# A change to a kernel

A Trainium2 kernel in Tile. Each change is traced through the code before it is run; then its result is given, and at the end why.

## The inputs

From the reference program:

~~~python
D_MODEL = 1024
BATCH = 1
SEQ = 128
DEPTH = 1
DEC_BATCH = 1
DEC_SEQ = 2048
PAST_LEN = 128
GRID_W = 64
N_MIXERS = 2
HGRN_EXPAND = 128
HGRN_HEADS = D_MODEL // HGRN_EXPAND
HGRN_DK = HGRN_EXPAND
HGRN_DV = D_MODEL // HGRN_HEADS
CHUNK = 32
N_HGRN = (DEPTH + N_MIXERS - 1) // N_MIXERS
N_CONV = DEPTH // N_MIXERS
CONV_W = 3
D_FF = 2816
N_MOD = 6
EPS = 1e-6
kernel_name = "hybrid_hgrn2_shortconv_dit_step"
_drawn_inputs = setup_inputs
def setup_inputs(seed: int = 0) -> dict:
    key = jax.random.key(seed)
    ks = jax.random.split(key, 22)
    hk = HGRN_HEADS * HGRN_DK
    hv = HGRN_HEADS * HGRN_DV
    def nrm(k, shape, scale):
        return jax.random.normal(k, shape, jnp.float32) * scale
    return {
        "x_prompt": nrm(ks[0], (BATCH, SEQ, D_MODEL), 1.0),
        "x_sample": nrm(ks[1], (DEC_BATCH, DEC_SEQ, D_MODEL), 1.0),
        "state_hgrn": nrm(ks[2], (DEC_BATCH, N_HGRN, 2, HGRN_HEADS, HGRN_DK, HGRN_DV), 0.5),
        "c": nrm(ks[3], (DEC_BATCH, D_MODEL), 1.0),
        "c_ctx": nrm(ks[4], (D_MODEL,), 1.0),
        "ada_w": nrm(ks[5], (DEPTH, D_MODEL, N_MOD * D_MODEL), 0.5 * D_MODEL ** -0.5),
        "ada_b": nrm(ks[6], (DEPTH, N_MOD * D_MODEL), 0.02),
        "norm_mix_w": 1.0 + nrm(ks[7], (DEPTH, D_MODEL), 0.05),
        "norm_ffn_w": 1.0 + nrm(ks[8], (DEPTH, D_MODEL), 0.05),
        "hgrn_w_in": nrm(ks[9], (N_HGRN, D_MODEL, 3 * hk + 2 * hv), D_MODEL ** -0.5),
        "hgrn_lower_bounds": nrm(ks[10], (2, N_HGRN + 1, hk), 0.1),
        "hgrn_gnorm_w": 1.0 + nrm(ks[11], (N_HGRN, HGRN_DV), 0.05),
        "hgrn_w_out": nrm(ks[12], (N_HGRN, hv, D_MODEL), hv ** -0.5),
        "sconv_w_in": nrm(ks[13], (N_CONV, D_MODEL, 3 * D_MODEL), D_MODEL ** -0.5),
        "sconv_conv_w": nrm(ks[14], (N_CONV, CONV_W, D_MODEL), CONV_W ** -0.5),
        "sconv_conv_b": nrm(ks[15], (N_CONV, D_MODEL), 0.01),
        "sconv_w_out": nrm(ks[16], (N_CONV, D_MODEL, D_MODEL), D_MODEL ** -0.5),
        "ffn_w_up": nrm(ks[17], (DEPTH, D_MODEL, 2 * D_FF), D_MODEL ** -0.5),
        "ffn_conv_w": nrm(ks[18], (DEPTH, CONV_W, D_FF), CONV_W ** -0.5),
        "ffn_conv_b": nrm(ks[19], (DEPTH, D_FF), 0.01),
        "ffn_w_down": nrm(ks[20], (DEPTH, D_FF, D_MODEL), D_FF ** -0.5),
        "final_norm_w": 1.0 + nrm(ks[21], (D_MODEL,), 0.05),
    }
def setup_inputs(seed=0):
    import zlib
    import numpy as np
    out = dict(_drawn_inputs(seed))
    spreads = {}
    factors = {'state_hgrn': 8.0, 'norm_ffn_w': 4.145, 'hgrn_gnorm_w': 5.545, 'ffn_conv_b': 26.512}
    for name, (base, spread) in spreads.items():
        noise = np.random.default_rng([zlib.crc32(name.encode()), seed]).standard_normal(out[name].shape)
        drawn = base * np.exp(spread * noise) if base else spread * noise
        out[name] = __import__('jax').numpy.asarray(drawn.astype(out[name].dtype))
    for name, factor in factors.items():
        out[name] = (out[name] * factor).astype(out[name].dtype)
    return out
~~~

## The kernel

This version passes the check below. Parts that the changes do not touch are left out, as marked.

~~~python
import bisect
import math
from contextlib import ExitStack
import concourse.bass as bass
import concourse.tile as tile
from concourse import mybir
from concourse.masks import make_identity
from concourse._compat import with_exitstack
F32 = mybir.dt.float32
F16 = mybir.dt.float16
U32 = mybir.dt.uint32
AF = mybir.ActivationFunctionType
ALU = mybir.AluOpType
PSUM = bass.MemoryType.PSUM
DRAM = bass.MemoryType.DRAM
P = 128
D = 1024
KT = D // P
HEADS = 8
NLAT = 2048
NCTX = 128
NTOK = NLAT + NCTX
NCB = 22
ROW = 64
EPS = 1e-6
WS = 64.0
IWS = 1.0 / WS
PIECES = [(0, 512), (512, 512), (1024, 512), (1536, 512), (2048, 128)]
CTX = 4
PV_ADAB = 0
PV_NM = 48
PV_NF = 56
PV_FW = 64
PV_LB = 72
PV_GN = 104
PV_CW = 105
PV_CB = 171
PV_C = 193
PV_N = 209
class Probe:
    def __init__(self, born, size):
        self.born = self.last = born
        self.size = size
    def __getitem__(self, _):
        return self
    def __getattr__(self, name):
        if name.startswith("__"):
            raise AttributeError(name)
        return lambda *a, **k: self
class Count:
    def __init__(self, clock):
        self.clock = clock
    def __getattr__(self, name):
        if name.startswith("__"):
            raise AttributeError(name)
        def op(*args, **kw):
            self.clock[0] += 1
            todo = [*args, *kw.values()]
            while todo:
                t = todo.pop()
                if isinstance(t, Probe):
                    t.last = self.clock[0]
                elif isinstance(t, (list, tuple)):
                    todo.extend(t)
        return op
class Counts:
    def __init__(self, clock):
        self.vector = self.scalar = self.tensor = self.gpsimd = self.sync = Count(clock)
CONST = {"I32", "I16", "ones", "mh", "pv", "gw64", "cws", "mod", "wmod", "g64"}
BASE = 16512
GRAIN = 512
TINY = 32
ARENA = 415 * 512
TINIES = 3 * 1024
NEVER = 1 << 60
AGE = 400
TRIES = 60
def nbytes(shape, dt):
    return math.prod(shape[1:]) * (2 if dt == F16 else 4)
def place(tiles, far):
    at = [0] * len(tiles)
    for grain, lo, hi, some in (
            (TINY, 0, TINIES, [i for i, t in enumerate(tiles) if t.size <= 256]),
            (GRAIN, TINIES, ARENA, [i for i, t in enumerate(tiles) if t.size > 256])):
        slots = (hi - lo) // grain
        size = lambda i: -(-tiles[i].size // grain)
        age = lambda i: tiles[i].last - tiles[i].born
        some.sort(key=lambda i: (age(i) < NEVER // 2, size(i) != 11, age(i) <= AGE,
                                 -min(size(i), 16), tiles[i].born))
        tries = 0
        while True:
            lives = [[] for _ in range(slots)]
            bad = None
            for i in some:
                t, n = tiles[i], size(i)
                packed = age(i) > AGE or n == 11
                room = []
                for lv in lives:
                    j = bisect.bisect(lv, (t.born, 0))
                    before = t.born - lv[j - 1][1] + 1 if j else NEVER
                    after = lv[j][0] - t.last + 1 if j < len(lv) else NEVER
                    room.append(min(before, after, far))
                best, where = 0, -1
                for st in (1 if n < 2 or n > 8 else 2 if n < 3 else 4, 1):
                    for s in range(0, slots - n + 1, st):
                        if room[s] > best:
                            g = min(room[s : s + n])
                            if g > best:
                                best, where = g, s
                                if packed or g == far:
                                    break
                    if where >= 0:
                        break
                if where < 0:
                    bad = i
                    break
                for lv in lives[where : where + n]:
                    bisect.insort(lv, (t.born, t.last))
                at[i] = lo + where * grain
            if bad is None:
                break
            tries += 1
            if tries > TRIES:
                return None
            some.remove(bad)
            some.insert(0, bad)
    return at
@with_exitstack
def backbone_kernel(ctx: ExitStack, tc: tile.TileContext, **io):
    nc = tc.nc
    ps = ctx.enter_context(tc.tile_pool(name="ps", bufs=4, space=PSUM))
    dr = ctx.enter_context(tc.tile_pool(name="dr", bufs=1, space=DRAM))
    clock = [0]
    tiles = []
    keep = []
    def probe(shape, dt, tag):
        tiles.append(Probe(clock[0], nbytes(shape, dt)))
        if tag in CONST:
            tiles[-1].born = 0
            keep.append(tiles[-1])
        return tiles[-1]
    def no_probe(shape, *_):
        return Probe(0, 0)
    stages(Counts(clock), probe, no_probe, no_probe, **io)
    for t in keep:
        t.last = NEVER
    at = next(a for a in (place(tiles, far) for far in (600, 300, 200, 100, 50, 20)) if a)
    arena = ctx.enter_context(nc.sbuf_tensor([P, ARENA // 4], F32))
    base = int(arena.addr) if hasattr(arena, "addr") else BASE
    uid = [0, 0]
    def tl(shape, dt, tag):
        uid[0] += 1
        assert nbytes(shape, dt) == tiles[uid[0] - 1].size
        return nc.alloc_sbuf_tensor_at(f"{tag}_{uid[0]}", shape, dt,
                                       offset=base + at[uid[0] - 1])[:]
    def pt(shape, tag, dt=F32):
        uid[1] += 1
        return ps.tile(shape, dt, tag=tag, name=f"{tag}_p{uid[1]}", bufs=4)
    def drt(shape, dt, tag):
        return dr.tile(shape, dt, tag=tag, name=tag)
    stages(nc, tl, pt, drt, **io)
def stages(nc, tl, pt, drt, xT, adaH, adaT, pvec, w_in, w_out, w_up, w_down, state, yT, st_out):
    V = nc.vector
    A = nc.scalar
    T = nc.tensor
    G = nc.gpsimd
    rt = tl
    def eight(group, shape, dt):
        return lambda k: tl(shape, dt, "x8")
    I32 = tl([P, P], F32, "I32")
    if not isinstance(I32, Probe):
        make_identity(nc, I32)
    I16 = tl([P, P], F16, "I16")
# ... lines 174 to 185 left out
        G.affine_select(out=mk[sl, 0], in_=mk[sl, 0], compare_op=ALU.is_ge, fill=0.0,
                        base=0, pattern=[[1, 64]], channel_multiplier=-1)
        G.affine_select(out=mk[sl, 1], in_=mk[sl, 1], compare_op=ALU.is_ge, fill=0.0,
                        base=0, pattern=[[-1, 64]], channel_multiplier=1)
# ... lines 190 to 199 left out
    for i in range(2):
        V.tensor_tensor(lbx[:, :, i], lbv[:, :, i], lbm, ALU.subtract)
    A.activation(lbx, lbx, AF.Exp)
    V.tensor_tensor(lbm, lbx[:, :, 0], lbx[:, :, 1], ALU.add)
    V.reciprocal(lbm, lbm)
    V.tensor_tensor(lbm, lbm, lbx[:, :, 0], ALU.mult)
    c0 = tl([P, 2, 8], F32, "c0")
    c1 = tl([P, 2, 8], F32, "c1")
    V.tensor_scalar(c0, lbm, 0.5, 0.5, ALU.mult, ALU.add)
    V.tensor_scalar(c1, lbm, -0.5, 0.5, ALU.mult, ALU.add)
    A.activation(cst, pv[:, PV_C : PV_C + 16].rearrange("p (s k) -> p s k", s=2), AF.Silu)
    gw64 = tl([P, 1], F32, "gw64")
    V.tensor_scalar_mul(gw64, pv[:, PV_GN : PV_GN + 1], WS)
    cws = tl([P, 66], F32, "cws")
    V.tensor_scalar_mul(cws, pv[:, PV_CW : PV_CW + 66], IWS)
    mod = tl([P, 48, 2], F32, "mod")
    def ada_add(j0, j1, acc):
        V.tensor_tensor(
            mod[:, j0:j1], acc,
            pv[:, PV_ADAB + j0 : PV_ADAB + j1].unsqueeze(2).to_broadcast([P, j1 - j0, 2]),
            ALU.add)
    def broadcast_c():
        out = []
        for i in range(2):
            t = rt([P, D], F32, "wp")
            for j in range(2):
                dg = rt([P, 4, P], F32, "sg")
                V.tensor_tensor(dg, I32.unsqueeze(1).to_broadcast([P, 4, P]),
                                cst[:, i, 4 * j : 4 * j + 4].unsqueeze(2)
                                .to_broadcast([P, 4, P]), ALU.mult)
                A.activation(t[:, j * 512 : (j + 1) * 512], spread(dg, 512, "sc"), AF.Copy)
            out.append(t)
        return out
    def ada_half(i, j0):
        pr = pt([2, 512], "pj")
        for k in range(KT):
            raw = rt([P, 512], F32, ("op", "qb", "kvb")[k % 3])
# ... lines 237 to 241 left out
        row = rt([2, 512], F32, "SB")
        A.activation(row, pr, AF.Copy)
        pc = pt([P, 4, 2], "sc")
        for k in range(4):
            T.transpose(pc[:, k], row[:, k * P : (k + 1) * P], I32[:2, :2])
        ada_add(j0, j0 + 4, pc)
        yield
    def ada_one(j, tag="wr"):
        raw = rt([P, D], F32, tag)
        i = j - 4 if j < 8 else j - 12
        nc.sync.dma_start(raw, adaT[i * P : (i + 1) * P, :])
        for s in range(2):
            junk = rt([P, D], F16, "og" if tag == "wr" else "SB")
            V.scalar_tensor_tensor(junk, raw, 1.0, cs[s], ALU.mult, ALU.mult,
                                   accum_out=mod[:, j, s : s + 1])
    wmod = tl([P, 2, 8, 2], F32, "wmod")
    def norm_scale(i, col, chunk, k0=0, k1=KT):
        V.scalar_tensor_tensor(
            wmod[:, i, k0:k1], mod[:, 8 * chunk + k0 : 8 * chunk + k1], 1.0,
            pv[:, col + k0 : col + k1].unsqueeze(2).to_broadcast([P, k1 - k0, 2]),
            ALU.add, ALU.mult)
    def rstd_diag(pss, n, tag):
        nb = n // P
        r = tl([P, 4], F32, "rs")
        V.tensor_scalar(r[:, :nb], pss[:, :nb], 1.0 / D, EPS, ALU.mult, ALU.add)
        r2 = tl([P, 4], F32, "rs2")
        G.tensor_tensor(r2[:, :nb], r[:, :nb], mh[:, :nb], ALU.pow)
        dg = rt([P, 4, P], F32, tag)
        V.tensor_tensor(dg[:, :nb], I32.unsqueeze(1).to_broadcast([P, nb, P]),
                        r2[:, :nb].unsqueeze(2).to_broadcast([P, nb, P]), ALU.mult)
        return dg
    def spread(dg, n, bank):
        bc = pt([P, 512], bank)
        for j in range(n // P):
            T.matmul(bc[:, j * P : (j + 1) * P], ones, dg[:, j], start=True, stop=True)
        return bc
    def norm(xs, n, tags, dtag, eng, finish, bank="sc"):
        acc = rt([P, 512], F32, tags[2])
        A.activation(acc[:, :n], xs[0][:, :n], AF.Square)
        for k in range(1, KT):
            sq = rt([P, 512], F32, tags[k % 2])
            A.activation(sq[:, :n], xs[k][:, :n], AF.Square)
            eng.tensor_tensor(acc[:, :n], acc[:, :n], sq[:, :n], ALU.add)
        yield
        pss = pt([P, 4], bank)
        for j in range(n // P):
            T.matmul(pss[:, j : j + 1], acc[:, j * P : (j + 1) * P], ones[:, 0:1],
                     start=True, stop=True)
        dg = rstd_diag(pss, n, dtag)
        yield
        finish(spread(dg, n, bank))
    norms = []
    def begin(g):
        next(g)
        norms.append(g)
    def tick():
        for g in list(norms):
            if next(g, 0) == 0:
                norms.remove(g)
    def modulated(xs, bc, n, i, chunk, s, alloc, ttag, ks=range(KT), pool=()):
        hs = []
        for k in ks:
            t = rt([P, 512], F32, ttag[k % len(ttag)])
            V.scalar_tensor_tensor(t[:, :n], xs[k][:, :n], wmod[:, i, k, s : s + 1],
                                   bc[:, :n], ALU.mult, ALU.mult)
# ... lines 307 to 309 left out
            if k in pool:
                A.activation(t[:, :n], t[:, :n], AF.Identity, bias=sh)
                G.tensor_tensor(h[:, 1, :], t[:, :n], h[:, 0, :], ALU.subtract)
            else:
                V.scalar_tensor_tensor(h[:, 1, :], t[:, :n], sh, h[:, 0, :],
                                       ALU.add, ALU.subtract)
            hs.append(h)
        return hs
    def load_w(src, dsthi, dstlo, scale=WS):
        raw = rt([P, D], F32, "wr")
        nc.sync.dma_start(raw, src)
        r3 = raw.rearrange("p (k c) -> p k c", c=P)
        if isinstance(scale, float):
            A.activation(dsthi, r3, AF.Copy, scale=scale)
        else:
            A.activation(dsthi, r3, AF.Identity, scale=scale)
        V.scalar_tensor_tensor(dstlo, r3, scale, dsthi, ALU.mult, ALU.subtract)
    def mm3(out, whl, hhl, n, first, last):
        T.matmul(out, whl[0], hhl[:, 0, :n], start=first, stop=False)
        T.matmul(out, whl[0], hhl[:, 1, :n], start=False, stop=False)
        T.matmul(out, whl[1], hhl[:, 0, :n], start=False, stop=last)
    H = {}
    XS = {}
    def load_x(p):
        t0, n = PIECES[p]
        XS[p] = []
        if p == CTX:
            xc = rt([P, KT, n], F32, "wr")
            get = lambda k: xc[:, k]
        else:
            get = eight(("even", "odd", "lv", "lv")[p], [P, 512], F32)
        for k in range(KT):
            x = get(k)
            nc.sync.dma_start(x[:, :n], xT[k * P : (k + 1) * P, t0 : t0 + n])
            XS[p].append(x)
    POOL = [(), (), (2, 4, 6), (2, 4, 6), (2, 4, 6)]
    def norm1_out(p, bc, ks=range(KT)):
        n = PIECES[p][1]
        def alloc(k):
            if n == 512:
                return tl([P, 2, 512], F16, "H")
            return tl([P, 2, n], F16, "Hc")
        H.setdefault(p, []).extend(
            modulated(XS[p], bc, n, 0, 0, int(p == CTX), alloc,
                      ["SB", "oT", "SB", "og"] if POOL[p] else ["SB"], ks,
                      pool=POOL[p]))
    def norm1(p, eng):
        begin(norm(XS[p], PIECES[p][1], SQ3, "o16", eng, lambda bc: norm1_out(p, bc)))
    SQ = ["o16", "oT", "og", "SB"]
    SQ3 = ["o16", "oT", "og"]
    def blk(t):
        return t.rearrange("p (b h c) -> p b h c", h=2, c=32)
    def half(t):
        return t.rearrange("p (b h c) -> p b h c", h=2, c=64)
    def qtr(t):
        return t.rearrange("p (b h g c) -> p b h g c", h=2, g=2, c=32)
    PC = {}
    spill = {}
    WT = {}
    def head_qf(hd, i):
        w = rt([P, 2, KT, P], F16, "wp")
        load_w(w_in[hd, i], w[:, 0], w[:, 1])
        WT.setdefault(hd, ([], []))[0].append(w)
    def head_vg(hd):
        wvg = WT[hd][1]
        wvg.extend(rt([P, KT, 2 * P], F16, "wp") for _ in range(2))
        for i in range(2):
            load_w(w_in[hd, 3 + i], wvg[0][:, :, i * P : (i + 1) * P],
                   wvg[1][:, :, i * P : (i + 1) * P])
    def head_weights(hd):
        for i in range(3):
            head_qf(hd, i)
        head_vg(hd)
    def qf_mm(hd, p, i, pj, ks):
        n = PIECES[p][1]
        w = WT[hd][0][i]
        for k in ks:
            mm3(pj[:, :n], (w[:, 0, k], w[:, 1, k]), H[p][k], n, k == 0, k == KT - 1)
    def qf_out(hd, p, i, pj):
        n = PIECES[p][1]
        small = n != 512
# ... lines 391 to 400 left out
        A.activation(ft, ft, AF.Identity, bias=c0[:, d, hd : hd + 1],
                     scale=c1[:, d, hd : hd + 1])
    def project_qf(hd, p, i):
        pj = pt([P, 512], "pj")
        qf_mm(hd, p, i, pj, range(KT))
        qf_out(hd, p, i, pj)
# ... lines 407 to 457 left out
    def unit1a(hd, p, u):
# ... lines 459 to 467 left out
        W = rt([P, 2, 256], F32, "W")
# ... lines 469 to 489 left out
            def bc32(t, g):
                return t[:, :nb, :, g].to_broadcast([P, nb, 2, 32])
# ... lines 492 to 546 left out
    def unit2(hd, p, u):
# ... lines 548 to 571 left out
        SF = un["SF"] = st["SF"]
# ... lines 573 to 625 left out
    def turn(hd, p):
        nb = PIECES[p][1] // P
        n = nb * P
        o16 = PC[hd, p]["o16"]
        pT = pt([P, 2, 512], "sc", F16)
        for i in range(2):
            for j in range(nb):
                c = slice(j * P, (j + 1) * P)
                T.transpose(pT[:, i, c], o16[:, i, c], I16)
        oT = rt([P, 2, 512], F16, "oT")
        A.activation(oT[:, :, :n], pT[:, :, :n], AF.Copy)
        sp = drt([P, 2, n], F16, f"sp{hd}_{p}")
        nc.sync.dma_start(sp, oT[:, :, :n])
        spill[hd, p] = sp
    def back(hd, p):
        st = PC[hd, p]
        if p == CTX - 1:
            SB = rt([P, 4, P], F32, "SB")
# ... lines 644 to 649 left out
        for j in range(3, -1, -1):
            dst = SB[:, j - 1] if j > 0 else (SBn[:, 3] if p > 0 else None)
            if dst is not None:
                V.scalar_tensor_tensor(dst, SB[:, j], D128[:, j], kvb[:, j * P : (j + 1) * P],
                                       ALU.mult, ALU.add)
    def back_out(hd, p):
        st = PC[hd, p]
        op, qb, SB = st["op"], st["qb"], st["SB"]
        po = pt([P, 512], "sc")
        for j in range(3, -1, -1):
            c = slice(j * P, (j + 1) * P)
            T.matmul(po[:, c], qb[:, c], SB[:, j], start=True, stop=True)
        V.tensor_tensor(op, po, op, ALU.add)
        norm_gate(hd, p)
    def scan_steps(hd):
# ... lines 665 to 691 left out
    NSEG = 8
    before, mid, after = {}, {}, {}
    for hd in range(HEADS):
        for i, lists in enumerate(scan_steps(hd)):
            for todo, items in zip((before, mid, after), lists):
                todo.setdefault(hd * NSEG + i, []).extend(items)
    def run(items):
        for f, *args in items:
            f(*args)
    a0, a1, a2 = (ada_half(i, j0) for i, j0 in enumerate((8, 0, 12)))
    bcs = []
    next(a0), next(a0)
    load_x(0)
    g0 = norm(XS[0], 512, SQ3, "o16", V, bcs.append)
    cs = broadcast_c()
    next(a0)
    norm_scale(0, PV_NM, 1, 0, 4)
    next(g0)
    next(a1)
    next(g0)
    next(a1)
    next(g0, 0)
    next(a1)
    for i in range(3):
        head_qf(0, i)
    norm1_out(0, bcs[0], range(4))
    pj0 = [pt([P, 512], "pj") for _ in range(3)]
    for k in range(4):
        for i in range(3):
            qf_mm(0, 0, i, pj0[i], (k,))
        if k == 1:
            for j in range(4, 8):
                ada_one(j, "wp")
            ada_add(4, 8, mod[:, 4:8])
            next(a2), next(a2), next(a2)
            norm_scale(0, PV_NM, 1, 4, 8)
    norm1_out(0, bcs[0], range(4, KT))
# ... lines 729 to 739 left out
    for hd in range(HEADS):
        for p in range(CTX):
            for part in range(2):
                i = hd * NSEG + 2 * p + part
                run(before[i])
                if i < 2:
                    tick()
                else:
                    project_qf(hd, p, 2 * part)
                    tick()
                run(mid.get(i, []))
                if part == 1:
                    project_vg(hd, p)
                elif i > 0:
                    project_qf(hd, p, 1)
                if (p, part) == (3, 1):
                    for i3 in range(3):
                        project_qf(hd, CTX, i3)
# ... lines 758 to 761 left out
                if i in (1, 3, 5):
                    if i == 3:
                        load_x(3)
                    norm1((i + 3) // 2, V)
                if hd > 0 and nada[0] < 48:
                    ada_one(nada[0])
                    nada[0] += 1
    ada_add(16, 48, mod[:, 16:48])
    norm_scale(1, PV_NF, 4)
    g64 = tl([P, 2, 8, 2], F32, "g64")
    for i, chunk in enumerate((2, 5)):
        V.tensor_scalar_mul(g64[:, i], mod[:, 8 * chunk : 8 * chunk + 8], IWS)
    Z7 = ("B11", "B21", "B22", "T1", "T2", "T3", "T4")
    HN = 256
    X = {}
    TT = {}
    OG = {}
    xsp = {}
    def load_res(p):
        t0, n = PIECES[p]
        X[p] = tl([P, KT, n], F32, "X")
        for m in range(KT):
            nc.sync.dma_start(X[p][:, m], xT[m * P : (m + 1) * P, t0 : t0 + n])
    def load_og(p, heads):
        n = PIECES[p][1]
        for k in heads:
            t = tl([P, 2, n], F16, "og2")
            nc.sync.dma_start(t, spill[k, p])
            OG[p, k] = t
    wo = []
    def load_wo(m):
        w = tl([P, 2, KT, P], F16, "wo")
        load_w(w_out[m], w[:, 0], w[:, 1], gw64)
        wo.append(w)
    def project(p, heads, ms=range(KT)):
        n = PIECES[p][1]
        s = int(p == CTX)
        for m in ms:
            pj = pt([P, 512], "pj")
            for k in heads:
                mm3(pj[:, :n], (wo[m][:, 0, k], wo[m][:, 1, k]), OG[p, k], n,
                    k == heads[0], k == heads[-1])
            x = X[p][:, m]
            V.scalar_tensor_tensor(x, pj[:, :n], g64[:, 0, m, s : s + 1], x, ALU.mult, ALU.add)
    def keep(p):
        n = PIECES[p][1]
        xsp[p] = drt([P, KT, n], F32, f"xsp{p}")
        for i in range(0, KT, 2):
            nc.sync.dma_start(xsp[p][:, i : i + 2], X[p][:, i : i + 2])
    def split(dst, src, scale=None):
        A.activation(dst[0], src, AF.Copy)
        V.tensor_tensor(dst[1], src, dst[0], ALU.subtract)
    def operands(p, x):
        TT[p] = {}
        def half2(z, src):
            t = TT[p][z] = tl([P, 2, 4, HN], F16, "T")
            split((t[:, 0], t[:, 1]), src)
        b11, b12, b21, b22 = (x[:, 4 * k : 4 * k + 4, HN * j : HN * j + HN]
                              for k in range(2) for j in range(2))
        half2("B11", b11)
# ... lines 822 to 824 left out
        eng = G if p > 1 else V
        eng.tensor_tensor(b11, b12, b11, ALU.subtract)
        eng.tensor_tensor(b12, b22, b12, ALU.subtract)
        eng.tensor_tensor(b22, b22, b11, ALU.subtract)
        eng.tensor_tensor(b21, b21, b22, ALU.subtract)
        yield
        half2("T1", b11)
# ... lines 832 to 836 left out
        half2("T4", b21)
    def norm2(p):
        x = X[p]
        n = PIECES[p][1]
        s = int(p == CTX)
        keep(p)
        def finish(bc):
            for k in range(KT):
                V.scalar_tensor_tensor(x[:, k], x[:, k], wmod[:, 1, k, s : s + 1], bc[:, :n],
                                       ALU.mult, ALU.mult)
                A.activation(x[:, k], x[:, k], AF.Identity, bias=mod[:, 24 + k, s : s + 1])
                if k == 3:
                    yield
            yield
            if p == CTX:
                TT[p] = tl([P, 2, KT, n], F16, "T")
                split((TT[p][:, 0], TT[p][:, 1]), x)
            else:
                yield from operands(p, x)
        def steps():
            bc = []
            yield from norm([x[:, k] for k in range(KT)], n, ["s", "s", "s"], "s", V, bc.append)
            yield from finish(bc[0])
        begin(steps())
    USP = {}
    def quad(cb, i):
        w = {}
        WQ[cb, i] = w
        def part(z, src):
            t = w[z] = tl([P, 2, 512], F16, "w7")
            A.activation(t[:, 0], src, AF.Copy, scale=WS)
            V.scalar_tensor_tensor(t[:, 1], src, WS, t[:, 0], ALU.mult, ALU.subtract)
        raw = []
        for j in range(2):
            raw.append(tl([P, D], F32, "r"))
            nc.sync.dma_start(raw[j], w_up[cb + j, i])
        yield
        a11, a12, a21, a22 = (raw[j][:, 512 * k : 512 * k + 512]
                              for j in range(2) for k in range(2))
        s1, s2, s3, s4 = (tl([P, 512], F32, "s") for _ in range(4))
        G.tensor_tensor(s1, a21, a22, ALU.add)
        G.tensor_tensor(s2, s1, a11, ALU.subtract)
        G.tensor_tensor(s3, a11, a21, ALU.subtract)
        G.tensor_tensor(s4, a12, s2, ALU.subtract)
        yield
        for z, src in (("A11", a11), ("A12", a12), ("A22", a22), ("A21", a21), ("S1", s1),
                       ("S2", s2), ("S3", s3), ("S4", s4)):
            part(z, src)
            yield
    WQ = {}
    PROD = {1: ("A11", "B11", "A", True), 2: ("A12", "B21", "B", True),
            6: ("S2", "T2", "A", False), 5: ("S1", "T1", "C", True),
            7: ("S3", "T3", "A", False), 3: ("S4", "B22", "C", False),
            4: ("A22", "T4", "A", False)}
    def product(q, i, w, T7):
        za, zb, bank, first = PROD[i]
        if first:
            q[bank] = pt([P, 512], "pj" if bank == "A" else "sc")
        out = q[bank][:, :HN]
        wt, tt = w[za], T7[zb]
        for k in range(4):
            ks = slice(k * P, k * P + P)
            for n, (a, b) in enumerate(((0, 0), (0, 1), (1, 0))):
                T.matmul(out, wt[:, a, ks], tt[:, b, k], start=first and k == 0 and n == 0,
                         stop=i in (2, 3, 4) and k == 3 and n == 2, skip_group_check=True)
        sc = q["scale"]
        (c11, c12), (c21, c22) = ([m[:, HN * j : HN * j + HN] for j in range(2)] for m in q["out"])
        def add(dst, src):
            V.scalar_tensor_tensor(dst, src, sc, dst, ALU.mult, ALU.add)
        if i == 1:
            A.activation(c11, out, AF.Copy, scale=sc)
        elif i == 2:
            add(c11, out)
        elif i == 6:
            A.activation(c12, out, AF.Copy, scale=sc)
        elif i == 7:
            A.activation(c22, out, AF.Copy, scale=sc)
            add(c22, q["C"][:, :HN])
        elif i == 3:
            add(c12, out)
        elif i == 4:
            A.activation(c21, out, AF.Copy, scale=sc)
    def conv(cols, p, n):
        for cb, y, a in cols:
            A.activation(y, a, AF.Identity, bias=pv[:, PV_CB + cb : PV_CB + cb + 1],
                         scale=cws[:, 22 + cb : 23 + cb])
        yield
        row = ROW if p != CTX else n
        for cb, y, a in cols:
            y3 = y.rearrange("p (r c) -> p r c", c=row)
            a3 = a.rearrange("p (r c) -> p r c", c=row)
            V.scalar_tensor_tensor(y3[:, :, 1:], a3[:, :, : row - 1], cws[:, cb : cb + 1],
                                   y3[:, :, 1:], ALU.mult, ALU.add)
            V.scalar_tensor_tensor(y3[:, :, : row - 1], a3[:, :, 1:], cws[:, 44 + cb : 45 + cb],
                                   y3[:, :, : row - 1], ALU.mult, ALU.add)
        yield
    ZU = ("B11", "B21", "T1", "T3", "T2", "T4", "B22")
    UD = {p: drt([P, 7, 2, NCB // 2, HN], F16, f"ud{p}") for p in range(CTX)}
    UC = drt([P, NCB, 2, NCTX], F16, "uc")
    pending = []
    def post(n=1):
        for _ in range(n):
            for g in pending[:3]:
                if next(g, 0) == 0:
                    pending.remove(g)
    def gate(cb, p, qa, qg):
        y = tl([P, 2, 2, HN], F32, "y")
        flat = y.rearrange("p j h c -> p (j h c)")
        yield from conv([(cb + j, flat[:, 512 * j : 512 * j + 512], qa["out"][j])
                         for j in range(2)], p, 512)
        A.activation(flat, flat, AF.Silu)
        yield
        V.tensor_tensor(flat, flat, qg["tile"], ALU.mult)
        yield
        u = tl([P, 7, 2, HN], F16, "u")
        def part(z, src):
            split((u[:, z : z + 2, 0], u[:, z : z + 2, 1]), src)
        t13 = tl([P, 2, HN], F32, "t")
        G.tensor_tensor(t13[:, 0], y[:, 0, 1], y[:, 0, 0], ALU.subtract)
        G.tensor_tensor(t13[:, 1], y[:, 1, 1], y[:, 0, 1], ALU.subtract)
        t24 = tl([P, 2, HN], F32, "t")
        G.tensor_tensor(t24[:, 0], y[:, 1, 1], t13[:, 0], ALU.subtract)
        G.tensor_tensor(t24[:, 1], y[:, 1, 0], t24[:, 0], ALU.subtract)
        part(0, y[:, :, 0])
        yield
        split((u[:, 6, 0], u[:, 6, 1]), y[:, 1, 1])
        yield
        part(2, t13)
        yield
        yield
        part(4, t24)
        nc.sync.dma_start(UD[p][:, :, :, cb // 2], u)
    def up(cb, p):
        qa, qg = ({"scale": s, "tile": tl([P, 2 * 512], F32, "c7")} for s in (1.0, IWS))
        for q in (qa, qg):
            q["out"] = [q["tile"][:, 512 * j : 512 * j + 512] for j in range(2)]
        for i in (1, 2, 6, 5, 7, 3, 4):
            while any(PROD[i][0] not in WQ.get((cb, j), {}) for j in range(2)):
                post()
            product(qa, i, WQ[cb, 0], TT[p])
            product(qg, i, WQ[cb, 1], TT[p])
            post()
            tick()
        pending.append(gate(cb, p, qa, qg))
    def gate_ctx(cb, pa, pg):
        n = NCTX
        y = tl([P, n], F32, "y")
        g = tl([P, n], F32, "y")
        A.activation(g, pg, AF.Copy, scale=IWS)
        yield from conv([(cb, y, pa)], CTX, n)
        A.activation(y, y, AF.Silu)
        yield
        G.tensor_tensor(y, y, g, ALU.mult)
        u = tl([P, 2, n], F16, "u")
        yield
        split((u[:, 0], u[:, 1]), y)
        nc.sync.dma_start(UC[:, cb], u)
    def up_ctx(cb):
        n = NCTX
        for j in range(2):
            pa, pg = pt([P, 512], "pj"), pt([P, 512], "pj")
            for pp, i in ((pa, 0), (pg, 1)):
                for k in range(KT):
                    wt = WQ[cb, i][("A11", "A12", "A21", "A22")[2 * j + k // 4]]
                    ks = slice(k % 4 * P, k % 4 * P + P)
                    mm3(pp[:, :n], (wt[:, 0, ks], wt[:, 1, ks]), TT[CTX][:, :, k], n,
                        k == 0, k == KT - 1)
            pending.append(gate_ctx(cb + j, pa[:, :n], pg[:, :n]))
            post()
    KP = NCB // 2
    MP = KT // 2
    RD = {}
    DW = [{} for _ in range(MP)]
    XD = {}
    UT = {}
    def load_rd(i):
        RD[i] = {}
        for j in range(2):
            m = 2 * i + j
            src = (w_down[:, :, m * P : (m + 1) * P]
                   .rearrange("(k h) p c -> h p k c", h=2))
            for h in range(2):
                r = RD[i]["A%d%d" % (j + 1, h + 1)] = tl([P, KP, P], F32, "rawd")
                nc.sync.dma_start(r, src[h])
    def part(i, z, src):
        t = DW[i][z] = tl([P, 2, KP, P], F16, "wd")
        A.activation(t[:, 0], src, AF.Copy, scale=WS)
        V.scalar_tensor_tensor(t[:, 1], src, WS, t[:, 0], ALU.mult, ALU.subtract)
    def blocks_down(i):
        load_rd(i)
        for z in ("A11", "A12", "A21", "A22"):
            part(i, z, RD[i][z])
            yield
    def sums_down(i):
        a11, a12, a21, a22 = (RD[i][z] for z in ("A11", "A12", "A21", "A22"))
        V.tensor_tensor(a22, a21, a22, ALU.add)
        part(i, "S1", a22)
        yield
        V.tensor_tensor(a21, a11, a21, ALU.subtract)
        part(i, "S3", a21)
        yield
        V.tensor_tensor(a11, a22, a11, ALU.subtract)
        part(i, "S2", a11)
        yield
        V.tensor_tensor(a12, a12, a11, ALU.subtract)
        part(i, "S4", a12)
        yield
    def load_xd(p, j, h, n=HN):
        x = tl([P, MP, n], F32, "x")
        for i in range(MP):
            XD[p, 2 * i + j, h] = x[:, i]
            nc.sync.dma_start(x[:, i], xsp[p][:, 2 * i + j, h * HN : h * HN + n])
    def load_uc():
        UT[CTX] = []
        for k in range(2):
            t = tl([P, NCB // 2, 2, NCTX], F16, "U")
            nc.sync.dma_start(t, UC[:, KP * k : KP * k + KP])
            UT[CTX].extend(t[:, i] for i in range(KP))
    def down_ctx(i):
        n = NCTX
        for j in range(2):
            m = 2 * i + j
            pd = pt([P, 512], "pj")
            for cb in range(NCB):
                w = DW[i]["A%d%d" % (j + 1, cb % 2 + 1)]
                mm3(pd[:, :n], (w[:, 0, cb // 2], w[:, 1, cb // 2]), UT[CTX][cb], n,
                    cb == 0, cb == NCB - 1)
            x = XD[CTX, m, 0]
            V.scalar_tensor_tensor(x, pd[:, :n], g64[:, 1, m, 1:2], x, ALU.mult, ALU.add)
    def load_ut(p, z):
        UT[p, z] = []
        for b in range(2):
            t = tl([P, KP, HN], F16, "U")
            nc.sync.dma_start(t, UD[p][:, ZU.index(z), b])
            UT[p, z].append(t)
    BANK = {}
    def down(p, n):
        za, zb, bank, first = PROD[n]
        for i in range(MP):
            if first and i % 2 == 0:
                BANK[bank, i // 2] = pt([P, 2, HN], "sc" if bank == "B" else "pj")
            while za not in DW[i]:
                post()
            get = lambda b: BANK[b, i // 2][:, i % 2]
            out = get(bank)
            w = DW[i][za]
            for k in range(KP):
                for q, (a, b) in enumerate(((0, 0), (0, 1), (1, 0))):
                    T.matmul(out, w[:, a, k], UT[p, zb][b][:, k],
                             start=first and i % 2 == 0 and k == 0 and q == 0,
                             stop=n in (2, 3, 4) and k == KP - 1 and q == 2,
                             skip_group_check=True)
            for src, j, h in {1: (("A", 0, 0),), 2: (("B", 0, 0),), 6: (("A", 0, 1),),
                              5: (("C", 1, 1),), 7: (("A", 1, 1),), 3: (("C", 0, 1),),
                              4: (("A", 1, 0),)}[n]:
                m = 2 * i + j
                x = XD[p, m, h]
                V.scalar_tensor_tensor(x, get(src), g64[:, 1, m, 0:1], x, ALU.mult, ALU.add)
            post()
            tick()
    def final_norm(p, h, n, bank="sc"):
        xs = [XD[p, m, h] for m in range(KT)]
        def finish(bc):
            t0 = PIECES[p][0] + h * HN
            r = tl([P, n], F32, "n")
            A.activation(r, bc[:, :n], AF.Copy)
            for m in range(KT):
                x = xs[m]
                w = pv[:, PV_FW + m : PV_FW + m + 1]
                V.scalar_tensor_tensor(x, x, w, r, ALU.mult, ALU.mult)
                nc.sync.dma_start(yT[m * P : (m + 1) * P, t0 : t0 + n], x)
        begin(norm(xs, n, ["n", "n", "n"], "n", V, finish, bank))
    EARLY = list(range(HEADS - 1))
    LATE = [HEADS - 1]
    ALL = EARLY + LATE
# ... lines 1112 to 1119 left out
            run(before.get(step, []))
            project(p, EARLY, (2 * i,))
            run(mid.get(step, []))
            project(p, EARLY, (2 * i + 1,))
            run(after.get(step, []))
            step += 1
    run(mid.get(step, []))
    load_og(2, ALL)
    load_res(2)
    for m in range(KT):
        project(2, ALL, (m,))
        tick()
        if m == 0:
            for p in (0, 1):
                load_og(p, LATE)
                project(p, LATE)
        if m in (1, 4):
            norm2(m // 4)
        if m == 5:
            load_og(3, ALL)
            load_res(3)
            load_og(CTX, ALL)
            load_res(CTX)
    pending.extend([quad(0, 0), quad(0, 1)])
    for m in range(KT):
        project(3, ALL, (m,))
        project(CTX, ALL, (m,))
        tick()
        if m == 1:
            norm2(2)
        if m > 1:
            post(2)
    post(20)
    norm2(3)
    norm2(CTX)
    for cb in range(0, NCB, 2):
        last = cb + 2 == NCB
        for p in range(CTX):
            up(cb, p)
            if p == 1 and cb:
                up_ctx(cb)
            if not last and p in (1, 2):
                pending.append(quad(cb + 2, p - 1))
            if last and p < 2:
                pending.append(blocks_down(p))
            if last and p == 2:
                load_uc()
                for j in range(2):
                    load_xd(CTX, j, 0, NCTX)
        if cb == 0:
            up_ctx(cb)
    pending.extend([blocks_down(2), blocks_down(3)])
    for i in range(MP):
        pending.append(sums_down(i))
    for i in range(MP):
        while "A22" not in DW[i]:
            post()
        down_ctx(i)
        tick()
        post(2)
        if i == 3:
            load_ut(0, PROD[1][1])
            load_xd(0, 0, 0)
    final_norm(CTX, 0, NCTX)
    NEED = {1: (0, 0), 6: (0, 1), 5: (1, 1), 4: (1, 0)}
    todo = [(p, n) for p in range(CTX)
            for n in ((1, 2, 6, 5, 7, 3, 4), (1, 6, 5, 7, 3, 2, 4))[p == CTX - 1]]
    for k, (p, n) in enumerate(todo):
        if k + 1 < len(todo):
            p1, n1 = todo[k + 1]
            if k:
                load_ut(p1, PROD[n1][1])
        down(p, n)
        if k == 0:
            load_ut(p1, PROD[n1][1])
        if k + 1 < len(todo) and n1 in NEED:
            load_xd(p1, *NEED[n1])
        if n in (3, 4):
            final_norm(p, int(n == 3), HN)
    while norms:
        tick()
    while norms:
        tick()
def kernel(**inputs):
    import numpy as np
    import concourse.bacc as bacc
    from concourse.bass_utils import run_bass_kernel_spmd as run
    g = {k: np.asarray(v) for k, v in inputs.items()}
    f = np.ascontiguousarray
    def cols(a):
        return a.reshape(-1, P).T
# ... lines 1211 to 1231 left out
    args = {k: nc.dram_tensor(k, a.shape, mybir.dt.from_np(a.dtype), kind="ExternalInput").ap()
            for k, a in arrays.items()}
    for k, shape in outs.items():
        args[k] = nc.dram_tensor(k, shape, F32, kind="ExternalOutput").ap()
    with tile.TileContext(nc) as tc:
        backbone_kernel(tc, **args)
    r = run(nc, [arrays], core_ids=[0]).results[0]
# ... lines 1239 to 1241 left out
~~~

## The check

Each version is built for the chip and then run in the instruction-level simulator with its race detector on. The run must end, and the outputs must be finite and agree with the reference within bounds. A version can fail by a data race, a semaphore race, a deadlock, NaN or inf, wrong values, a read of memory that it has not written, or a refusal by the build. The simulator fills memory that was never written with NaN and refuses most reads of bytes that still belong to an earlier tile. Tile gives a tile its slot at its first write; tiles of one tag take their slots in the order in which the code first writes them, while other ready work may be reordered; a deadlock over slots is found when the kernel is built.

## Change 1, to the kernel above

~~~diff
--- before.py
+++ after.py
@@ -87,13 +87,14 @@
         age = lambda i: tiles[i].last - tiles[i].born
         some.sort(key=lambda i: (age(i) < NEVER // 2, size(i) != 11, age(i) <= AGE,
                                  -min(size(i), 16), tiles[i].born))
-        tries = 0
+        tight = []
         while True:
             lives = [[] for _ in range(slots)]
             bad = None
             for i in some:
                 t, n = tiles[i], size(i)
-                packed = age(i) > AGE or n == 11
+                packed = (age(i) > AGE or n == 11
+                          or any(t.born <= b and a <= t.last for a, b in tight))
                 room = []
                 for lv in lives:
                     j = bisect.bisect(lv, (t.born, 0))
@@ -119,9 +120,9 @@
                 at[i] = lo + where * grain
             if bad is None:
                 break
-            tries += 1
-            if tries > TRIES:
+            if len(tight) > TRIES:
                 return None
+            tight.append((tiles[bad].born, tiles[bad].last))
             some.remove(bad)
             some.insert(0, bad)
     return at
@@ -873,14 +874,16 @@
         yield
         a11, a12, a21, a22 = (raw[j][:, 512 * k : 512 * k + 512]
                               for j in range(2) for k in range(2))
-        s1, s2, s3, s4 = (tl([P, 512], F32, "s") for _ in range(4))
-        G.tensor_tensor(s1, a21, a22, ALU.add)
-        G.tensor_tensor(s2, s1, a11, ALU.subtract)
-        G.tensor_tensor(s3, a11, a21, ALU.subtract)
-        G.tensor_tensor(s4, a12, s2, ALU.subtract)
-        yield
-        for z, src in (("A11", a11), ("A12", a12), ("A22", a22), ("A21", a21), ("S1", s1),
-                       ("S2", s2), ("S3", s3), ("S4", s4)):
+        for z, src in (("A11", a11), ("A12", a12), ("A22", a22), ("A21", a21)):
+            part(z, src)
+            yield
+        G.tensor_tensor(a22, a21, a22, ALU.add)
+        G.tensor_tensor(a21, a11, a21, ALU.subtract)
+        G.tensor_tensor(a11, a22, a11, ALU.subtract)
+        G.tensor_tensor(a12, a12, a11, ALU.subtract)
+        yield
+        yield
+        for z, src in (("S1", a22), ("S3", a21), ("S2", a11), ("S4", a12)):
             part(z, src)
             yield
     WQ = {}
@@ -909,9 +912,10 @@
             add(c11, out)
         elif i == 6:
             A.activation(c12, out, AF.Copy, scale=sc)
+        elif i == 5:
+            A.activation(c22, out, AF.Copy, scale=sc)
         elif i == 7:
-            A.activation(c22, out, AF.Copy, scale=sc)
-            add(c22, q["C"][:, :HN])
+            add(c22, out)
         elif i == 3:
             add(c12, out)
         elif i == 4:
@@ -934,11 +938,12 @@
     UD = {p: drt([P, 7, 2, NCB // 2, HN], F16, f"ud{p}") for p in range(CTX)}
     UC = drt([P, NCB, 2, NCTX], F16, "uc")
     pending = []
+    gates = []
     def post(n=1):
         for _ in range(n):
-            for g in pending[:3]:
-                if next(g, 0) == 0:
-                    pending.remove(g)
+            for todo in (gates, pending):
+                while todo and next(todo[0], 0) == 0:
+                    todo.pop(0)
     def gate(cb, p, qa, qg):
         y = tl([P, 2, 2, HN], F32, "y")
         flat = y.rearrange("p j h c -> p (j h c)")
@@ -958,32 +963,30 @@
         G.tensor_tensor(t24[:, 0], y[:, 1, 1], t13[:, 0], ALU.subtract)
         G.tensor_tensor(t24[:, 1], y[:, 1, 0], t24[:, 0], ALU.subtract)
         part(0, y[:, :, 0])
-        yield
         split((u[:, 6, 0], u[:, 6, 1]), y[:, 1, 1])
         yield
         part(2, t13)
-        yield
         yield
         part(4, t24)
         nc.sync.dma_start(UD[p][:, :, :, cb // 2], u)
     def up(cb, p):
-        qa, qg = ({"scale": s, "tile": tl([P, 2 * 512], F32, "c7")} for s in (1.0, IWS))
-        for q in (qa, qg):
-            q["out"] = [q["tile"][:, 512 * j : 512 * j + 512] for j in range(2)]
+        qs = []
+        for i, s in enumerate((1.0, IWS)):
+            t = tl([P, 2 * 512], F32, "c7")
+            qs.append({"scale": s, "tile": t,
+                       "out": [t[:, 512 * j : 512 * j + 512] for j in range(2)]})
         for i in (1, 2, 6, 5, 7, 3, 4):
             while any(PROD[i][0] not in WQ.get((cb, j), {}) for j in range(2)):
                 post()
-            product(qa, i, WQ[cb, 0], TT[p])
-            product(qg, i, WQ[cb, 1], TT[p])
+            for j in range(2):
+                product(qs[j], i, WQ[cb, j], TT[p])
             post()
             tick()
-        pending.append(gate(cb, p, qa, qg))
-    def gate_ctx(cb, pa, pg):
+        gates.append(gate(cb, p, *qs))
+    def gate_ctx(cb, a, g):
         n = NCTX
         y = tl([P, n], F32, "y")
-        g = tl([P, n], F32, "y")
-        A.activation(g, pg, AF.Copy, scale=IWS)
-        yield from conv([(cb, y, pa)], CTX, n)
+        yield from conv([(cb, y, a)], CTX, n)
         A.activation(y, y, AF.Silu)
         yield
         G.tensor_tensor(y, y, g, ALU.mult)
@@ -1001,7 +1004,10 @@
                     ks = slice(k % 4 * P, k % 4 * P + P)
                     mm3(pp[:, :n], (wt[:, 0, ks], wt[:, 1, ks]), TT[CTX][:, :, k], n,
                         k == 0, k == KT - 1)
-            pending.append(gate_ctx(cb + j, pa[:, :n], pg[:, :n]))
+            a, g = tl([P, n], F32, "y"), tl([P, n], F32, "y")
+            A.activation(a, pa[:, :n], AF.Copy)
+            A.activation(g, pg[:, :n], AF.Copy, scale=IWS)
+            pending.append(gate_ctx(cb + j, a, g))
             post()
     KP = NCB // 2
     MP = KT // 2
@@ -1150,24 +1156,23 @@
         if m > 1:
             post(2)
     post(20)
+    norm2(CTX)
     norm2(3)
-    norm2(CTX)
     for cb in range(0, NCB, 2):
         last = cb + 2 == NCB
         for p in range(CTX):
             up(cb, p)
-            if p == 1 and cb:
+            if p == 1:
                 up_ctx(cb)
-            if not last and p in (1, 2):
-                pending.append(quad(cb + 2, p - 1))
+                if not last:
+                    pending.extend([quad(cb + 2, 0), quad(cb + 2, 1)])
             if last and p < 2:
                 pending.append(blocks_down(p))
-            if last and p == 2:
-                load_uc()
-                for j in range(2):
-                    load_xd(CTX, j, 0, NCTX)
-        if cb == 0:
-            up_ctx(cb)
+    while gates:
+        post()
+    load_uc()
+    for j in range(2):
+        load_xd(CTX, j, 0, NCTX)
     pending.extend([blocks_down(2), blocks_down(3)])
     for i in range(MP):
         pending.append(sums_down(i))
~~~

### Trace

1. The diff, hunk by hunk.
 - `place`: `tries` becomes a list `tight` of (born, last) spans, and tiles overlapping such a span become `packed`. It touches SBUF arena addresses only.
 - `quad`: the four "s" tiles go. The A parts are made first, then the sums are written in place into the two "r" tiles. The part order is now A11, A12, A22, A21, S1, S3, S2, S4.
 - `product`: c22 is copied from bank C at i == 5, and bank A is added at i == 7.
 - `post`: there are two lists, `gates` and `pending`, and only the head of each is advanced.
 - `gate`: two yields are dropped.
 - `up`: a list `qs` replaces qa and qg, and the gate goes to `gates`.
 - `gate_ctx`/`up_ctx`: pa and pg are copied at once to SBUF "y" tiles.
 - Main loop: norm2(CTX) comes before norm2(3), up_ctx runs at p == 1 for every cb, both quads are queued there, and load_uc/load_xd(CTX) move behind `while gates: post()`.

2. `place`. Can two live tiles get the same bytes? `packed` only decides whether the search stops at the first `g > best`. `g = min(room[s : s + n])` with best starting at 0 still demands a positive gap in every slot, and `insort` records the span. Termination: each failure appends to `tight`, and `if len(tight) > TRIES: return None` ends the attempt, after which the next `far` is tried. Addresses stay disjoint among live tiles.

3. `quad` algebra. Before: s1 = a21+a22, s2 = s1-a11, s3 = a11-a21, s4 = a12-s2. After: a22 = a21+a22 (S1); a21 = a11-a21, with both still original (S3); a11 = a22-a11 = S1-a11 (S2); a12 = a12-a11 = a12-S2 (S4). The pairs `("S1", a22), ("S3", a21), ("S2", a11), ("S4", a12)` agree. The A parts read raw before the overwrites in program order. Those readers are ScalarE and VectorE and the writer is GpSimd on the same tensor, so the orderings are same-tensor dependencies that the framework tracks. Each GpSimd op stays on its own partitions, all operands are SBUF F32, and no PSUM is involved.

4. `product`. Weighted by sc, with bank A cumulative: i=1 gives c11 = P1; i=2 adds P2; i=6 gives c12 = P1+P6; i=5 now gives c22 = P5; i=7 adds A = P1+P6+P7; i=3 adds C = P5+P3 to c12; i=4 gives c21 from A. Previously c22 was A first and then +C, so the sum is the same. Bank C is read before its `stop` at i=3. The Trainium skill's PSUM page allows a synchronised read of a partial sum inside a group. The i=3 matmul writes C after that read, a write-after-read dependency. Does the C bank now outlive anything? No: its last read is still at i=3, with two C tiles and two B tiles of "sc" per `up`.

5. `post`. `while todo and next(todo[0], 0) == 0: todo.pop(0)`: a yield gives None, which is not 0, so one step is taken. An exhausted generator gives 0, is popped, and the next one is stepped. The loop ends on an empty list.

6. Can `up` spin for ever on `PROD[i][0] not in WQ...`? For cb=0, quad(0,0) has 1+4+2+4 = 11 yields. Posts before `up(0,0)` are 6·2+20 = 32. The twelfth ends quad 0 and starts quad 1, which ends at the 23rd. For cb=2: at cb=0, p=1, the list holds two gate_ctx (4 yields each, two steps taken in up_ctx) and then two quads. That leaves 6 steps plus 11 for quad 0. p=2 and p=3 give 14 posts, and `up(2,0)` posts on until quad 1 has A11. The later waits for S2, S1, S3 and S4 are met by the same generator. cb=20 is identical, because the quads were queued at cb=18. No spin arises.

7. Is A21 present for `up_ctx(cb)`? It is made before any S part, and `up(cb,0)` already needs S4. So it exists at p=1.

8. Is TT[CTX] written before `up_ctx(0)`, which now comes earlier? norm2(CTX) takes its first step in `begin`. The second tick step makes `dg` and later ones run `finish`, and TT[CTX] is set by about the fourth or fifth tick. `up(0,0)` and `up(0,1)` tick 14 times, so it closes. norm2(3) has 21 ticks before `up(0,3)`, far above the few yields of its norm, `finish` and `operands`; `operands` is partly left out, but it has been fed by the same ticks.

9. Gates: yields are conv 2, silu 1, mult 1, part 0 one, part 2 one, which is 6; the seventh step ends the gate with the DMA into UD. Each `up` posts at least 7 times, so at most one gate is queued when the next is appended. The final `while gates` finishes gate(20,3) before any `load_ut`.

10. UC: is it complete when `load_uc` is traced? The gate_ctx generators are in `pending`, not `gates`, so `while gates` alone does not cover them. Count for cb=20: blocks_down(0), queued after p=0, ends at the fifth of the 7 posts of `up(20,1)`. The two gate_ctx need 4+4 yields, and the ninth post ends the second. Posts available are 2 in up_ctx, 7 in p=2 and 7 in p=3, so 16. UC[:, 20] and UC[:, 21] are written in trace order before the load. Earlier columns precede the quads in the list and are done.
 Is quad(20,1) perhaps still at the head when blocks_down(0) is queued? S4 is registered before i=3, and the post after i=5 has already ended it.

11. `gate_ctx` values: `a` is pa unscaled, and conv applies cws, which carries IWS, as for pa before. `g` has scale IWS. Both are written in up_ctx before the generator's first read. pa and pg are now released earlier, which eases "pj". The later VectorE shifts read SBUF `a`, and GpSimd reads SBUF `g`. All are legal.

12. Down stage: pending is blocks_down(1) (ended before), then blocks 2, blocks 3, sums 0 to 3 in sequence. `while "A22" not in DW[i]` and `while za not in DW[i]` both progress. Each sums_down follows its own blocks_down, so the in-place RD writes come after the A parts.

13. Space. In `up(cb,3)`: T 28 KiB·4 = 112, TT[CTX] 4, old w7 28, new w7 about 10, raw 8, c7 16, y 4, u 7, t 4, so about 193 KiB plus small constants. The large region is 409·512 = 209,408 bytes, 204.5 KiB. In down_ctx(3): 29 tiles of 5,632 (13 wd + 16 rawd) = 163,328, plus UC 11,264 and x 4,096 = 178,688. Sequential quads and the lost "s" tiles lower the demand. Fragmentation cannot be computed by hand, but six `far` values and 60 retries each stand behind it.

14. Weighing. Algebra, order and liveness all close. The riskiest new access is `load_uc` reading UC while the writers sit in `pending`, closed by the count of 9 needed against 16 posts. The remaining doubt is whether the greedy placement finds a fit, and the estimated peaks leave room. The forecast is a pass.

Verdict before the run: it passes the check (chance of passing: 88 in 100).

### Result

The version passed the check.

## Why change 1 passed

A near version produced NaN or inf:

~~~text
NonfiniteError: uc_15456 has 65536 nan elements, 18.181818181818183%
~~~

From that version to this one (the hunks that bear on the fault; 2 others are left out):

~~~diff
--- before.py
+++ after.py
@@ -1166,14 +1161,17 @@
     for cb in range(0, NCB, 2):
         last = cb + 2 == NCB
-        up(cb, (0, 1))
-        up_ctx(cb)
-        if not last:
-            pending.extend([quad(cb + 2, 0), quad(cb + 2, 1)])
-        else:
-            pending.extend([blocks_down(0), blocks_down(1)])
-            load_uc()
-            for j in range(2):
-                load_xd(CTX, j, 0, NCTX)
-        up(cb, (2, 3))
+        for p in range(CTX):
+            up(cb, p)
+            if p == 1:
+                up_ctx(cb)
+                if not last:
+                    pending.extend([quad(cb + 2, 0), quad(cb + 2, 1)])
+            if last and p < 2:
+                pending.append(blocks_down(p))
+    while gates:
+        post()
+    load_uc()
+    for j in range(2):
+        load_xd(CTX, j, 0, NCTX)
     pending.extend([blocks_down(2), blocks_down(3)])
     for i in range(MP):
~~~

The easiest place to break was `load_uc`, which reads all of UC. Its last two columns are written by `gate_ctx` generators in `pending`, a list that `while gates: post()` does not test. Each `gate_ctx` has 4 yields, so the ninth post ends the second. `up_ctx` gives 2, `up(20, 2)` gives 7 and `up(20, 3)` gives 7. That is 16 before the drain, so `nc.sync.dma_start(UC[:, cb], u)` is traced for columns 20 and 21 before the read.

In the near version `load_uc()` stood directly behind `up_ctx(cb)` in the last round, before `up(cb, (2, 3))`. Only 2 posts had gone by: the first generator was part-way and the second had not started.

The message fits exactly. 65536 at 18.18 % means 360448 elements, which is 128 × 11 × 2 × 128, one half-load of UC. The NaN part is 2 of 11 columns, and a column has 32768 elements. That the two are 20 and 21 follows from the code.

The code shows that a generator's write exists only once it has been stepped to that line, and a dependency that the framework tracks by itself does not order a read behind a write traced later. The NaN fill comes from the check's own rules.

On a chip. No chip run of this version is shown, and a pass in the simulator leaves that open.

The trace in hindsight. The forecast was right. Step 10 decided it: it asked whether UC is complete at `load_uc` and counted 9 posts needed against 16, which recounts correctly. The near run confirms that this count was the real risk.
Step 13 is false in "60 retries": `if len(tight) > TRIES` is tested before the append, so 61 retries are allowed. Its two totals, 193 KiB and 178,688 bytes, recount correctly.
Step 3 rests on unprinted behaviour, namely that accesses to the same arena tensor are tracked. Step 8 leans on `operands`, which is partly left out; `norm` is printed whole. By that code step 8 is one tick late on `dg`: `begin` takes the first step, so the first tick makes `dg`, and the fourth tick sets `TT[CTX]`, well inside the 14. Step 13 left the greedy fit open; the pass settles it for this build, along with the early read of bank C in step 4 as far as the simulator judges.

To carry over. When a change moves a read of a buffer filled by stepped generators, or moves those generators to another list, count the steps each still needs against the steps taken before the read. A drain of one list says nothing about writers queued in another.
